# A change to a kernel

A Trainium2 kernel in Tile. Each change is traced through the code before it is run; then its result is given, and at the end why.

## The inputs

From the reference program:

~~~python
D_MODEL = 1024
BATCH = 1
SEQ = 2048
DEPTH = 1
DEC_BATCH = 1
DEC_SEQ = 512
PAST_LEN = 128
D_MIX = D_MODEL
D_RWKV = D_MIX // 2
D_ATTN = D_MIX - D_RWKV
RWKV_HEAD = 64
N_RWKV_HEADS = D_RWKV // RWKV_HEAD
ATTN_HEAD = 64
N_ATTN_HEADS = D_ATTN // ATTN_HEAD
DECAY_LORA = 64
ICLR_LORA = 64
RWKV_COLS = 4 * D_RWKV + DECAY_LORA + ICLR_LORA
ATTN_COLS = 4 * D_ATTN
D_IN = RWKV_COLS + ATTN_COLS
N_DIR = 2
GRID_W = 64
NA_ROWS = 8
NA_COLS = 16
RMS_EPS = 1e-6
LNX_EPS = 64e-5
kernel_name = 'hybrid_rwkv7_natten2d_encoder'
_first_inputs = setup_inputs
_narrow_inputs = setup_inputs
~~~

The reference program's inputs, by name, type and shape:

~~~text
x_prompt: float32 [1, 2048, 1024]
x_sample: float32 [1, 512, 1024]
norm_g: float32 [1, 1024]
w_in: float32 [1, 1024, 4224]
shift_mu: float32 [1, 2176]
w0: float32 [1, 2, 512]
w_up: float32 [1, 2, 64, 512]
a0: float32 [1, 2, 512]
a_up: float32 [1, 2, 64, 512]
k_k: float32 [1, 512]
k_a: float32 [1, 512]
r_k: float32 [1, 8, 64]
lnx_g: float32 [1, 512]
lnx_b: float32 [1, 512]
q_norm_g: float32 [1, 64]
k_norm_g: float32 [1, 64]
rpb: float32 [1, 8, 15, 31]
w_out: float32 [1, 1024, 1024]
~~~

## The kernel

This version passes the check below. Parts that the changes do not touch are left out, as marked.

~~~python
import numpy as np
import concourse.bass as bass
import concourse.bass_isa as bass_isa
import concourse.tile as tile
from concourse import mybir
F32 = mybir.dt.float32
F32R = mybir.dt.float32r
F16 = mybir.dt.float16
I32 = mybir.dt.int32
AF = mybir.ActivationFunctionType
ALU = mybir.AluOpType
AX = mybir.AxisListType
PSUM = bass.MemoryType.PSUM
DRAM = bass.MemoryType.DRAM
NTOK = 2560
NTILE = 20
# ... lines 17 to 29 left out
    before = (s < t).astype(np.float32)
# ... lines 31 to 38 left out
def bias_layout(rpb):
# ... lines 40 to 43 left out
    for name, (r0, k0, nr, rows) in kinds.items():
        per = []
        for ct in range(4):
# ... lines 47 to 50 left out
            rs = np.clip(r - 4, 0, rows - 8)
# ... lines 52 to 60 left out
def layouts(inp):
# ... lines 62 to 66 left out
        for part in (1, 0, 2, 3):
            cols.append(part * 512 + p * 128 + np.arange(128))
    wr = np.stack([w[:, c].reshape(8, 128, 128).transpose(1, 0, 2) for c in cols])
    wa = w[:, 2176:].reshape(8, 128, 4, 2, 256).transpose(2, 3, 1, 0, 4)
    mu = np.stack([a["shift_mu"][0][c] for c in cols], 1)
    up = np.concatenate([a["w_up"][0].transpose(1, 0, 2), a["a_up"][0].transpose(1, 0, 2)], 0)
# ... lines 73 to 90 left out
class Ref:
    def __init__(self, buf, steps, arr, dt):
        self.buf, self.steps, self.arr, self.dt = buf, steps, arr, dt
    @property
    def shape(self):
# ... lines 96 to 100 left out
    def rearrange(self, pat, **sizes):
        return Ref(self.buf, self.steps + (lambda a: a.rearrange(pat, **sizes),), view_rearrange(self.arr, pat, sizes),
                   self.dt)
    def to_broadcast(self, shape):
        shape = list(shape)
# ... lines 106 to 144 left out
        self.wrote, self.read, self.before, self.closed = [], [], [], False
# ... lines 146 to 149 left out
class Plan:
    ENGINES = ("tensor", "vector", "scalar", "gpsimd", "sync")
# ... lines 152 to 158 left out
    def pool(self, bufs=1, **kw):
        return PlanPool(self, self.tc.alloc_tile_pool(bufs=bufs, **kw), kw.get("space") == PSUM, bufs)
    def engine(self, name):
        return PlanEngine(self, name)
    def add(self, eng, call, args, kw):
# ... lines 164 to 173 left out
        for refs, wr in ((reads, False), (writes, True)):
# ... lines 175 to 215 left out
    def run(self):
# ... lines 217 to 237 left out
        while left:
# ... lines 239 to 246 left out
            if best is None:
                raise RuntimeError("the plan's buffers wait for each other")
# ... lines 249 to 314 left out
        self.plan, self.name = plan, name
# ... lines 316 to 319 left out
        self.plan, self.pool, self.psum, self.bufs, self.turns = plan, pool, psum, bufs, {}
    def tile(self, shape, dt, name, tag=None, bufs=None):
        tag, bufs = tag or name, bufs or self.bufs
        turn = self.turns.setdefault(tag, [])
        b = Buf(lambda: self.pool.tile(shape, dt, tag=tag, name=name, bufs=bufs), shape, dt, self.psum,
                turn[-bufs] if len(turn) >= bufs else None)
        turn.append(b)
        return b
    def release(self):
        self.pool.release()
def encoder_layer(tc, x, wr, wa, wo, ng, mu, up, w0, a0, kk, ka, rk, lg, lb, gq, gk,
                  b_top, b_mid, b_bot, b_smp, ident, mask, sgn, smask, blk, y):
    plan = Plan(tc)
    T, V, S, G, D = (plan.engine(e) for e in Plan.ENGINES)
    biases = [b_top, b_mid, b_mid, b_bot, b_smp]
    cst = plan.pool(name="cst", bufs=1)
    dr = plan.pool(name="dr", bufs=1, space=DRAM)
    ps = plan.pool(name="ps", bufs=2, space=PSUM)
    def bank(tag, n=512):
        return ps.tile([128, n], F32, tag=tag, name=tag)
    def const(src, shape, name):
        t = cst.tile(shape, F32, name=name)
        D.dma_start(t, src)
        return t
    idt = const(ident, [128, 128], "idt")
# ... lines 345 to 347 left out
    V.scalar_tensor_tensor(out=ang, in0=ngt, scalar=-1.0, in1=ngt, op0=ALU.mult, op1=ALU.max)
    hmu = cst.tile([128, 17], F32, name="hmu")
    omu = cst.tile([128, 17], F32, name="omu")
    V.tensor_scalar(out=hmu, in0=mut, scalar1=0.5, scalar2=None, op0=ALU.mult)
    V.tensor_scalar(out=omu, in0=mut, scalar1=-1.0, scalar2=1.0, op0=ALU.mult, op1=ALU.add)
    def dram(shape, name, dt=F32):
        return dr.tile(shape, dt, name=name)
    zl = [dram([128, 512], f"zl{b}") for b in range(5)]
    zrk = [[dram([2, 128, 512], f"zrk{p}_{b}") for b in range(5)] for p in range(4)]
    zvg = [[dram([2, 128, 512], f"zvg{p}_{b}") for b in range(5)] for p in range(4)]
    vtok = [[dram([2, 512, 128], f"vtok{p}_{b}") for b in range(5)] for p in range(4)]
    ssd = [[dram([2, 8, 2, 64], f"ssd{p}_{b}") for b in range(5)] for p in range(4)]
# ... lines 360 to 365 stand in the diff
        t = pool.tile([128, n], F32, tag="rst" + tag, name="rsq_t")
        V.tensor_scalar(out=r[:].bitcast(I32), in0=v[:].bitcast(I32), scalar1=1, scalar2=-1,
                        op0=ALU.logical_shift_right, op1=ALU.bitwise_xor)
        V.tensor_scalar(out=r[:].bitcast(I32), in0=r[:].bitcast(I32), scalar1=0x5F3759E0, scalar2=None, op0=ALU.add)
        for _ in range(4):
            V.tensor_tensor(out=t, in0=r, in1=r, op=ALU.mult)
            V.tensor_tensor(out=t, in0=t, in1=v, op=ALU.mult)
            V.tensor_scalar(out=t, in0=t, scalar1=-0.5, scalar2=1.5, op0=ALU.mult, op1=ALU.add)
            V.tensor_tensor(out=r, in0=r, in1=t, op=ALU.mult)
        return r
    def natural(ap):
# ... lines 377 to 389 stand in the diff
        V.reciprocal(m1[:, 2:3], m1[:, 1:2])
        gs = pool.tile([128, 8], F32, tag=tag + "gs", name="gs")
# ... lines 392 to 399 stand in the diff
    xpool = plan.pool(name="xpool", bufs=1)
    xh = [xpool.tile([128, 8, 512], F16, name=f"xh{b}") for b in range(5)]
    xl = [xpool.tile([128, 8, 512], F16, name=f"xl{b}") for b in range(5)]
    apool = plan.pool(name="apool", bufs=1)
    kT = apool.tile([128, 4, NTOK], F32, name="kT")
    vsc = apool.tile([128, 2], F32, name="vsc")
    p1 = plan.pool(name="p1", bufs=2)
    if True:
# ... lines 408 to 412 left out
        V.tensor_scalar(out=gq8, in0=gqt, scalar1=0.125, scalar2=None, op0=ALU.mult)
        for b in range(5):
            xt = [None] * 4
            ss = p1.tile([128, 4], F32, tag="ss", name="ss")
            for j in range(4):
# ... lines 418 to 420 left out
                S.activation(out=jk, in_=xt[j], func=AF.Square, accum_out=ss[:, j:j + 1])
            V.tensor_scalar(out=ss, in0=ss, scalar1=1.0 / 1024, scalar2=1e-6, op0=ALU.mult, op1=ALU.add)
            rs = rsqrt(p1, ss, 4, "x")
            V.tensor_scalar(out=rs, in0=rs, scalar1=1024.0, scalar2=None, op0=ALU.mult)
            for j in range(4):
                V.tensor_scalar(out=xt[j], in0=xt[j], scalar1=rs[:, j:j + 1], scalar2=None, op0=ALU.mult)
            for k in range(8):
                pt = bank("tr")
                for j in range(4):
# ... lines 430 to 435 stand in the diff
                V.tensor_scalar(out=vsc[:, e:e + 1], in0=m1[:, 1:2], scalar1=2.0 ** -6, scalar2=None, op0=ALU.mult)
            if kind == "g":
                hs = p1.tile([128, 1], F32, tag="hs", name="hs")
                V.tensor_scalar(out=hs, in0=m1[:, 3:4], scalar1=0.5, scalar2=None, op0=ALU.mult)
            ec = slice(256 * e, 256 * e + 256)
            for b in range(5):
# ... lines 442 to 444 left out
                for j in range(4):
                    pa = bank("acc", n=256)
                    n = 0
                    for wt, xx in ((lo, xh), (hi, xl), (hi, xh)):
                        for k in range(8):
                            T.matmul(pa, xx[b][:, k, j * 128:(j + 1) * 128], wt[:, k], start=n == 0, stop=n == 23)
                            n += 1
                    if kind in "kq":
                        S.activation(out=z[:, j], in_=pa, func=AF.Copy, scale=m1[:, 3:4])
                        sq = p1.tile([128, 256], F32, tag="sq", name="sq")
                        G.tensor_tensor(out=sq, in0=z[:, j], in1=z[:, j], op=ALU.mult)
                        V.tensor_reduce(out=ss[:, j * 4:j * 4 + 4], in_=sq[:].rearrange("p (h d) -> p h d", d=64),
                                        op=ALU.add, axis=AX.X)
                    elif kind == "v":
                        vt = p1.tile([128, 256], F32, tag="gz", name="vt", bufs=3)
                        S.activation(out=vt, in_=pa, func=AF.Copy, scale=2.0 ** -19)
                        dst = vad[b * 512:(b + 1) * 512, ec].rearrange("(r t c) e -> t r c e", t=4, c=16)
                        D.dma_start(dst[j], vt)
                    else:
                        gz = p1.tile([128, 256], F32, tag="gz", name="gz", bufs=3)
                        th = p1.tile([128, 256], F32, tag="sq", name="gth")
                        S.activation(out=gz, in_=pa, func=AF.Copy, scale=m1[:, 3:4])
                        S.activation(out=th, in_=pa, func=AF.Tanh, scale=hs)
                        V.scalar_tensor_tensor(out=gz, in0=th, scalar=1.0, in1=gz, op0=ALU.add, op1=ALU.mult)
                        D.dma_start(sgd[b][j][:, ec], gz)
                if kind in "kq":
                    V.tensor_scalar(out=ss, in0=ss, scalar1=1.0 / 64, scalar2=1e-6, op0=ALU.mult, op1=ALU.add)
                    rs = rsqrt(p1, ss, 16, "n")
                    zv = z[:].rearrange("p j (h d) -> p (j h) d", d=64)
                    V.tensor_tensor(out=zv, in0=zv, in1=rs[:, :, None].to_broadcast([128, 16, 64]), op=ALU.mult)
                    for p in range(2):
                        pt = bank("tr")
                        for j in range(4):
                            T.transpose(pt[:, j * 128:(j + 1) * 128], z[:, j, p * 128:(p + 1) * 128], idt)
                        if kind == "q":
                            qt = p1.tile([128, 512], F32, tag="qt", name="qt")
                            S.activation(out=qt, in_=pt, func=AF.Copy, scale=gq8)
                            D.dma_start(qtd[b][2 * e + p], qt)
                        else:
                            S.activation(out=natural(kT[:, 2 * e + p, b * 512:(b + 1) * 512]), in_=tiled(pt[:]),
# ... lines 485 to 561 stand in the diff
            w0c = (0, 8, 24, 32)[ct]
            vb = {}
            def vblock(g):
                if g not in vb:
                    st = p3.tile([128, 512], F32, tag="vst", name="vst", bufs=1)
                    src = vad[g * 256:(g + 1) * 256].rearrange("(r c) e -> r c e", c=64)
                    D.dma_start(st, src[:, w0c:w0c + 32])
                    h = p3.tile([128, 512], F16, tag="vh", name="vh", bufs=5)
                    l = p3.tile([128, 512], F16, tag="vl", name="vl", bufs=5)
                    S.copy(out=h, in_=st)
                    G.tensor_tensor(out=l, in0=st, in1=h, op=ALU.subtract)
                    vb[g] = (h, l)
                return vb[g]
            for rb in range(5):
# ... lines 576 to 583 left out
                po = bank("o")
                sums = p3.tile([128, 8], F32, tag="sums", name="sums")
                for h in range(8):
# ... lines 587 to 600 left out
                    pt = bank("tr")
                    for i in range(ng_):
                        T.transpose(pt[:, i * 128:(i + 1) * 128], pe[:, i * 128:(i + 1) * 128], idt)
                    ph = p3.tile([128, 512], F16, tag="ph", name="ph")
                    pl = p3.tile([128, 512], F16, tag="pl", name="pl")
                    S.copy(out=ph[:, 0:nk], in_=pt[:, 0:nk])
                    V.tensor_tensor(out=pl[:, 0:nk], in0=pt[:, 0:nk], in1=ph[:, 0:nk], op=ALU.subtract)
                    n = 0
                    for i in range(ng_):
                        vh, vl = blocks[i]
                        cs = slice(i * 128, (i + 1) * 128)
                        for pp, vv in ((pl, vh), (ph, vl), (ph, vh)):
                            T.matmul(po[:, h * 64:(h + 1) * 64], pp[:, cs], vv[:, h * 64:(h + 1) * 64],
# ... lines 614 to 622 left out
                                in1=sums[:, :, None].to_broadcast([128, 8, 64]), op=ALU.mult)
                G.tensor_tensor(out=o, in0=o, in1=sg, op=ALU.mult)
                pt = bank("tr")
                for i in range(4):
                    T.transpose(pt[:, i * 128:(i + 1) * 128], o[:, i * 128:(i + 1) * 128], idt)
                mx = p3.tile([128, 4, 128], F32, tag="o", name="amx")
                S.copy(out=mx[:].rearrange("p i q -> p (i q)"), in_=pt)
# ... lines 630 to 637 stand in the diff
    apool.release()
    xpool.release()
# ... lines 640 to 653 stand in the diff
    rkt = const3(rk, [128, 4], "rkt")
    lgt = const3(lg, [128, 4], "lgt")
    lbt = const3(lb, [128, 4], "lbt")
    mkt = const3(mask, [128, 2, 128], "mkt")
    sgt = const3(sgn, [128, 1], "sgt")
    smt = const3(smask, [128, 520], "smt")
    for t in (w0t, a0t, kat, rkt, lgt, lbt):
        V.tensor_scalar(out=t, in0=t, scalar1=0.5, scalar2=None, op0=ALU.mult)
    oka = c3.tile([128, 4], F32, name="oka")
    V.tensor_scalar(out=oka, in0=kat, scalar1=-1.0, scalar2=1.0, op0=ALU.mult, op1=ALU.add)
    rkb = c3.tile([128, 4, 128], F32, name="rkb")
    for p in range(4):
        V.tensor_scalar(out=rkb[:, p], in0=bkt, scalar1=rkt[:, p:p + 1], scalar2=None, op0=ALU.mult)
    s2s = []
    for i in range(2):
        t = c3.tile([128, 8, 65], F32, name=f"s2_{i}")
        G.memset(t[:, :, 0:1], 0.0)
        s2s.append(t)
    sts = [[], []]
    for d in range(2):
        for i in range(3):
            t = c3.tile([128, 128], F32, name=f"st{d}_{i}")
# ... lines 676 to 706 stand in the diff
        Em = p4.tile([128, 8, 65], F32, tag="Em", name="Em", bufs=1)
        flat = Em[:].rearrange("p c s -> p (c s)")
        V.tensor_tensor_scan(flat, smt, s2[:].rearrange("p c s -> p (c s)"), 0.0, ALU.mult, ALU.add)
        E = p4.tile([128, 8, 65], F32, tag="E", name="E", bufs=1)
        S.activation(out=E[:].rearrange("p c s -> p (c s)"), in_=flat, func=AF.Exp, scale=HALF_C)
# ... lines 712 to 744 stand in the diff
                l0 = 64 * h
                pa = bank3()
                for u in range(4):
                    T.matmul(pa[:, u * 128:(u + 1) * 128], both(AK[l0:l0 + 64, c + u]), both(QR[l0:l0 + 64, c + u]),
# ... lines 749 to 755 stand in the diff
                T.transpose(pt[:, u * 128:(u + 1) * 128], both(AK[:, c + u]), idt)
            S.activation(out=AT[:, c:c + 4].rearrange("p c d -> p (c d)"), in_=pt, func=AF.Copy, scale=sgt)
        return J
    def inverse(jobs):
        p = jobs[0]["p"]
        ad = dr.tile([64, 1024], F32, tag="ad", name="ad", bufs=2)
        units = lambda ap: ap.rearrange("p c h t -> p (c h) t")
        for d, J in enumerate(jobs):
            dst = ad[32 * d:32 * d + 32].rearrange("(u k) (s t) -> k s u t", k=2, t=32)
            for k in range(2):
                l0 = 32 * k
                D.dma_start(dst[k], units(J["SC"][l0:l0 + 32])[:, :, l0:l0 + 32])
        mt = p4.tile([64, 32, 32], F32, tag="mt", name="mt", bufs=1)
        D.dma_start(mt[:].rearrange("p s t -> p (s t)"), ad)
        rs = p4.tile([64, 32], F32, tag="rs", name="rs")
        for d, J in enumerate(jobs):
            D.dma_start(rs[32 * d:32 * d + 32], ssd[p][J["b"]][d].rearrange("c h (k t) -> (c h k) t", t=32))
        V.tensor_scalar(out=rs, in0=rs, scalar1=1e-24, scalar2=2.0, op0=ALU.max, op1=ALU.mult)
        V.reciprocal(rs, rs)
# ... lines 775 to 793 stand in the diff
            SU = units(SC[:])
            t_ = td[0, 32 * d:32 * d + 32].rearrange("(u k) (s t) -> k s u t", k=2, t=32)
            tt = td[1, 32 * d:32 * d + 32].rearrange("(u k) (s t) -> k s u t", k=2, t=32)
            D.dma_start(SU[0:32, :, 0:32], tt[0])
            D.dma_start(SU[32:64, :, 32:64], tt[1])
            t11 = p4.tile([32, 16, 32], F32, tag="t11", name="t11", bufs=1)
            D.dma_start(t11, t_[0])
            bs = p4.tile([64, 16, 32], F32, tag="bs", name="bs", bufs=1)
            pb = bank3("inv")
            for u in range(16):
                T.matmul(pb[32:64, 32 * u:32 * u + 32], SU[0:32, u, 32:64], t11[:, u], start=True, stop=True)
            S.activation(out=bs[32:64].rearrange("p u t -> p (u t)"), in_=pb[32:64], func=AF.Copy, scale=-1.0)
            pb = bank3("inv")
            for u in range(16):
                T.matmul(pb[0:32, 32 * u:32 * u + 32], bs[32:64, u], SU[32:64, u, 32:64], start=True, stop=True)
            S.copy(out=SU[0:32, :, 32:64], in_=pb[0:32].rearrange("p (u t) -> p u t", t=32))
            J["UV"] = UV = p4.tile([128, 8, 128], F32, tag="UV", name="UV", bufs=4)
            D.dma_start(UV[64:128], vtok[p][J["b"]][d].rearrange("(c s) d -> s c d", s=64))
# ... lines 812 to 814 left out
    def chain_chunk(J, c, yt):
        d, QR, SC, AT, UV, gt = (J[k] for k in ("d", "QR", "SC", "AT", "UV", "g"))
        last_of_job = c == (7 if d == 0 else 0)
        S0 = None if J["first"] and c == (0 if d == 0 else 7) else state[d]
# ... lines 819 to 832 left out
        zs = p4.tile([64, 128], F32, tag=f"zs{d}", name="zs")
        S.copy(out=zs, in_=pz[0:64, 0:128])
# ... lines 835 to 837 left out
        S.copy(out=UV[0:64, c], in_=pu[0:64, 0:128])
        for h in range(2):
            l0 = 64 * h
            T.matmul(pu[l0:l0 + 64, 128:192], AT[:, c, l0:l0 + 64], UV[:, c, l0:l0 + 64], start=True, stop=True)
        S1 = next_state(d)
        scale = not (d == 1 and last_of_job)
        for l, q in halves:
            src = pu[l, 128:192]
            if S0 is None:
                if scale:
                    V.tensor_scalar(out=S1[l, q], in0=src, scalar1=gt[l, gcol:gcol + 1], scalar2=None, op0=ALU.mult)
                else:
                    V.tensor_copy(S1[l, q], src)
            elif scale:
                junk = p4.tile([128, 1], F32, tag="junk", name="junk", bufs=4)
                V.tensor_tensor_reduce(out=S1[l, q], in0=src, in1=S0[l, q], scale=gt[l, gcol:gcol + 1], scalar=0.0,
                                       op0=ALU.add, op1=ALU.max, accum_out=junk[l])
            else:
                V.tensor_tensor(out=S1[l, q], in0=src, in1=S0[l, q], op=ALU.add)
        state[d] = S1
        for h in range(2):
            l0 = 64 * h
            T.matmul(pz[64:128, l0:l0 + 64], SC[:, c, h, 64:128], UV[:, c, l0:l0 + 64],
                     start=S0 is None, stop=S0 is None or h == 1)
        r0, y0 = 64 * (c % 2), (c // 2) * 128
        S.copy(out=yt[r0:r0 + 64, y0:y0 + 128], in_=pz[64:128, 0:128])
    def finish_job(J, t):
        p, b = J["p"], J["b"]
        if (p, b) not in ydone:
# ... lines 867 to 873 stand in the diff
        mean = p4.tile([128, 8], F32, tag="mean", name="mean")
        V.tensor_reduce(out=mean, in_=t3, op=ALU.add, axis=AX.X)
        V.tensor_scalar(out=mean, in0=mean, scalar1=1.0 / 64, scalar2=None, op0=ALU.mult)
        G.tensor_tensor(out=t3, in0=t3, in1=mean[:, :, None].to_broadcast([128, 8, 64]), op=ALU.subtract)
        sq = y1
        S.activation(out=sq, in_=t, func=AF.Square)
        var = p4.tile([128, 8], F32, tag="var", name="var")
        V.tensor_reduce(out=var, in_=sq[:].rearrange("p (g e) -> p g e", e=64), op=ALU.add, axis=AX.X)
        V.tensor_scalar(out=var, in0=var, scalar1=1.0 / 64, scalar2=64e-5, op0=ALU.mult, op1=ALU.add)
        rs = rsqrt(p4, var, 8, "f")
        G.tensor_tensor(out=t3, in0=t3, in1=rs[:, :, None].to_broadcast([128, 8, 64]), op=ALU.mult)
        vt = p4.tile([128, 512], F32, tag="fv", name="fv", bufs=1)
        gt = p4.tile([128, 512], F32, tag="fg", name="fg", bufs=1)
# ... lines 887 to 893 stand in the diff
            T.transpose(pt[:, j * 128:(j + 1) * 128], t[:, j * 128:(j + 1) * 128], idt)
        yn = sq
        S.activation(out=yn, in_=pt, func=AF.Identity, scale=lgt[:, p:p + 1], bias=lbt[:, p:p + 1])
        G.tensor_tensor(out=yn, in0=yn, in1=vt, op=ALU.add)
        G.tensor_tensor(out=tiled(vt[:]), in0=natural(yn[:]), in1=natural(gt[:]), op=ALU.mult)
        for j in range(4):
            D.dma_start(mixd[4 * b + j][p], vt[:, j * 128:(j + 1) * 128])
    N = len(steps)
    J = {}
    def do_prep(n):
        if n < N:
            p, bs = steps[n]
            J[n] = [prep(p, d, bs[d]) for d in range(2)]
# ... lines 907 to 918 stand in the diff
        plan.boost = 0
        for d in range(2):
# ... lines 921 to 926 stand in the diff
    ps3.release()
    ps5 = plan.pool(name="ps5", bufs=4, space=PSUM)
    p5 = plan.pool(name="p5", bufs=2)
    woh = p5.tile([128, 8, 1024], F32R, name="woh", bufs=1)
    wol = p5.tile([128, 8, 1024], F32R, name="wol", bufs=1)
    for k in range(8):
        w = p5.tile([128, 1024], F32, tag="wst", name="wst", bufs=3)
        D.dma_start(w, wo[:, k])
        S.copy(out=woh[:, k], in_=w)
        V.tensor_tensor(out=wol[:, k], in0=w, in1=woh[:, k].bitcast(F32), op=ALU.subtract)
    for i in range(NTILE):
# ... lines 938 to 944 left out
        S.copy(out=mh, in_=m)
        V.tensor_tensor(out=ml, in0=m, in1=mh[:].bitcast(F32), op=ALU.subtract)
        for n in range(2):
            pa = ps5.tile([128, 512], F32, tag="out", name="out")
            q = 0
            for a_, w_ in ((ml, woh), (mh, wol), (mh, woh)):
# ... lines 951 to 960 left out
def kernel(**inputs):
# ... lines 962 to 966 left out
    for name in IN_NAMES:
        arrays[f"in_{name}_dram"] = host[name]
        args.append(nc.dram_tensor(f"in_{name}_dram", host[name].shape, mybir.dt.from_np(host[name].dtype),
                                   kind="ExternalInput").ap())
    args.append(nc.dram_tensor("out_0_dram", (NTILE, 128, 1024), F32, kind="ExternalOutput").ap())
# ... lines 972 to 978 left out
~~~

## The check

Each version is built for the chip and then run in the instruction-level simulator with its race detector on. The run must end, and the outputs must be finite and agree with the reference within bounds. A version can fail by a data race, a semaphore race, a deadlock, NaN or inf, wrong values, a read of memory that it has not written, or a refusal by the build. The simulator fills memory that was never written with NaN and refuses most reads of bytes that still belong to an earlier tile. Tile gives a tile its slot at its first write; tiles of one tag take their slots in the order in which the code first writes them, while other ready work may be reordered; a deadlock over slots is found when the kernel is built. The race detector takes semaphore waits and drains, with what follows from them, as order. Queue order serves between TensorE's matmuls and transposes, except in the row-tile case below; on another engine it does not order a compute instruction's write after an earlier compute instruction's read, whatever the distance. It also counts as data races, when nothing orders them, two engines on one PSUM bank and 32-partition quadrant, reads included; two matmuls from different row tiles of one tiling mode into one bank and quadrant; and two Pool instructions in which different Q7 cores both read or both write the same 16 partitions, the cores being counted from each operand's start partition. A wait on an engine's compute instruction covers its earlier compute instructions. Most reads of SBUF or PSUM bytes last written under another tensor's name are refused, padding included.

## Change 1, to the kernel above

~~~diff
--- before.py
+++ after.py
@@ -360,6 +360,7 @@
     qtd = [[dram([128, 512], f"qtd{b}_{p}") for p in range(4)] for b in range(5)]
     vad = dram([NTOK, 512], "vad")
     sgd = [dram([4, 128, 512], f"sgd{b}") for b in range(5)]
+    xd = [dram([2, 128, 8, 512], f"xd{b}", F16) for b in range(5)]
     mixd = [[dram([128, 128], f"mix{i}_{k}") for k in range(8)] for i in range(NTILE)]
     def rsqrt(pool, v, n, tag):
         r = pool.tile([128, n], F32, tag="rsr" + tag, name="rsq_r")
@@ -377,13 +378,13 @@
         return ap.rearrange("p (r t c) -> p t r c", t=4, c=16)
     def tiled(ap):
         return ap.rearrange("p (t r c) -> p t r c", t=4, c=16)
-    def wprep(pool, src, n, tag):
-        w = pool.tile([128, 8, n], F32, tag=tag + "w", name="w_" + tag, bufs=2)
+    def wprep(pool, src, n, tag, stage=2, keep=2):
+        w = pool.tile([128, 8, n], F32, tag=tag + "w", name="w_" + tag, bufs=stage)
         D.dma_start(w, src)
         am = pool.tile([128, 8], F32, tag=tag + "am", name="am")
         V.tensor_reduce(out=am, in_=w, op=ALU.max, axis=AX.X, apply_absolute_value=True)
         V.tensor_tensor(out=am, in0=am, in1=ang, op=ALU.mult)
-        m1 = pool.tile([128, 4], F32, tag=tag + "m", name="m1", bufs=3)
+        m1 = pool.tile([128, 4], F32, tag=tag + "m", name="m1", bufs=keep + 1)
         V.tensor_reduce(out=m1[:, 0:1], in_=am, op=ALU.max, axis=AX.X)
         G.partition_all_reduce(m1[:, 1:2], m1[:, 0:1], 128, bass_isa.ReduceOp.max)
         V.tensor_scalar(out=m1[:, 1:2], in0=m1[:, 1:2], scalar1=1e-20, scalar2=None, op0=ALU.max)
@@ -392,8 +393,8 @@
         V.tensor_scalar(out=gs, in0=ngt, scalar1=m1[:, 2:3], scalar2=2.0 ** 14, op0=ALU.mult, op1=ALU.mult)
         V.tensor_scalar(out=m1[:, 3:4], in0=m1[:, 1:2], scalar1=2.0 ** -24, scalar2=None, op0=ALU.mult)
         V.tensor_tensor(out=w, in0=w, in1=gs[:, :, None].to_broadcast([128, 8, n]), op=ALU.mult)
-        hi = pool.tile([128, 8, n], F16, tag=tag + "h", name="hi_" + tag)
-        lo = pool.tile([128, 8, n], F16, tag=tag + "l", name="lo_" + tag)
+        hi = pool.tile([128, 8, n], F16, tag=tag + "h", name="hi_" + tag, bufs=keep)
+        lo = pool.tile([128, 8, n], F16, tag=tag + "l", name="lo_" + tag, bufs=keep)
         S.copy(out=hi, in_=w)
         G.tensor_tensor(out=lo, in0=w, in1=hi, op=ALU.subtract)
         return hi, lo, m1
@@ -430,6 +431,8 @@
                     T.transpose(pt[:, j * 128:(j + 1) * 128], xt[j][:, k * 128:(k + 1) * 128], idt)
                 S.copy(out=xh[b][:, k], in_=pt)
                 V.tensor_tensor(out=xl[b][:, k], in0=pt, in1=xh[b][:, k], op=ALU.subtract)
+            D.dma_start(xd[b][0], xh[b])
+            D.dma_start(xd[b][1], xl[b])
         for gi, kind, e in [(g, kd, e) for g, kd in ((1, "k"), (2, "v"), (0, "q"), (3, "g")) for e in range(2)]:
             hi, lo, m1 = wprep(p1, wa[gi, e], 256, "wa")
             if kind == "v":
@@ -485,77 +488,79 @@
                                          func=AF.Copy, scale=gkt)
     print("phase 1", plan.run())
     p1.release()
-    p2 = plan.pool(name="p2", bufs=2)
     kkt = cst.tile([128, 4], F32, name="kkt")
     D.dma_start(kkt, kk)
     bkt = cst.tile([128, 128], F32, name="bkt")
     D.dma_start(bkt, blk)
-    ub = p2.tile([128, NTOK + 4], F32, name="ub", bufs=1)
-    for c in (0, 2049, 2562):
-        G.memset(ub[:, c:c + 1], 0.0)
-    def ucol(b):
-        return 1 + 512 * b if b < 4 else 2050
-    def rwkv_group(gi):
-        p, part = (gi - 1) // 4, "krvg"[(gi - 1) % 4] if gi else "l"
-        hi, lo, m1 = wprep(p2, wr[gi], 128, "wr")
-        om = p2.tile([128, 1], F32, tag="om", name="om")
-        V.tensor_tensor(out=om, in0=omu[:, gi:gi + 1], in1=m1[:, 3:4], op=ALU.mult)
-        zs = {}
-        def shifted(b):
-            z = zs.pop(b)
-            c = ucol(b)
-            sm = p2.tile([128, 512], F32, tag="sm", name="sm", bufs=4)
-            G.tensor_tensor(out=sm, in0=ub[:, c - 1:c + 511], in1=ub[:, c + 1:c + 513], op=ALU.add)
-            V.scalar_tensor_tensor(out=z, in0=sm, scalar=hmu[:, gi:gi + 1], in1=z, op0=ALU.mult, op1=ALU.add)
-            if part == "l":
-                S.activation(out=z[0:64], in_=z[0:64], func=AF.Tanh)
-                D.dma_start(zl[b], z)
-            elif part == "k":
-                D.dma_start(zrk[p][b][1], z)
-                k2 = p2.tile([128, 512], F32, tag="sm", name="k2", bufs=4)
-                S.activation(out=k2, in_=z, func=AF.Square, scale=kkt[:, p:p + 1])
-                pq = bank("tr")
-                T.matmul(pq[0:2], bkt[:, 0:65:64], k2, start=True, stop=True)
-                for d in range(2):
-                    s2 = p2.tile([2, 512], F32, tag="sm", name="s2", bufs=4)
-                    dst = s2[:].rearrange("p (c s) -> p c s", s=64)
-                    V.tensor_copy(dst[:, :, ::-1] if d else dst, pq[0:2].rearrange("p (c s) -> p c s", s=64))
-                    D.dma_start(ssd[p][b][d].rearrange("c h t -> h c t"), dst)
-            elif part == "r":
-                D.dma_start(zrk[p][b][0], z)
-            elif part == "v":
-                D.dma_start(zvg[p][b][0], z)
-                for d in range(2):
-                    if d:
-                        zr = p2.tile([128, 512], F32, tag="sm", name="zr", bufs=4)
-                        V.tensor_copy(zr[:].rearrange("p (c s) -> p c s", s=64)[:, :, ::-1],
-                                      z[:].rearrange("p (c s) -> p c s", s=64))
-                        z = zr
-                    pt = bank("tr")
-                    for j in range(4):
-                        T.transpose(pt[:, j * 128:(j + 1) * 128], z[:, j * 128:(j + 1) * 128], idt)
-                    vt = p2.tile([128, 4, 128], F32, tag="sm", name="vt2", bufs=4)
-                    S.copy(out=vt[:].rearrange("p j d -> p (j d)"), in_=pt)
-                    D.dma_start(vtok[p][b][d].rearrange("(j s) d -> s j d", s=128), vt)
-            else:
-                th = p2.tile([128, 512], F32, tag="sm", name="gth2", bufs=4)
-                S.activation(out=th, in_=z, func=AF.Tanh, scale=0.5)
-                V.scalar_tensor_tensor(out=z, in0=th, scalar=1.0, in1=z, op0=ALU.add, op1=ALU.mult)
-                D.dma_start(zvg[p][b][1], z)
-        for b in range(5):
-            pa = bank("acc")
-            n = 0
-            for wt, xx in ((lo, xh), (hi, xl), (hi, xh)):
-                for k in range(8):
-                    T.matmul(pa, wt[:, k], xx[b][:, k], start=n == 0, stop=n == 23)
-                    n += 1
-            z = zs[b] = p2.tile([128, 512], F32, tag="zz", name="zz", bufs=3)
-            S.activation(out=natural(z[:]), in_=tiled(pa[:]), func=AF.Copy, scale=om)
-            S.activation(out=natural(ub[:, ucol(b):ucol(b) + 512]), in_=tiled(pa[:]), func=AF.Copy, scale=m1[:, 3:4])
-            if 0 < b < 4:
-                shifted(b - 1)
-        shifted(3)
-        shifted(4)
+    pool_keep = [5]
+    def rwkv_weights(pool, gi):
+        hi, lo, m1 = wprep(pool, wr[gi], 128, "wr", 1, pool_keep[0])
+        return {"gi": gi, "p": (gi - 1) // 4, "part": "krvg"[(gi - 1) % 4] if gi else "l", "hi": hi, "lo": lo, "m1": m1}
+    def rwkv_block(pool, take, W, b, xhb, xlb):
+        pa = take()
+        n = 0
+        for wt, xx in (("lo", xhb), ("hi", xlb), ("hi", xhb)):
+            for k in range(8):
+                T.matmul(pa, W[wt][:, k], xx[:, k], start=n == 0, stop=n == 23)
+                n += 1
+        ub = pool.tile([128, 514], F32, tag="ub", name="ub", bufs=6)
+        S.activation(out=natural(ub[:, 1:513]), in_=tiled(pa[:]), func=AF.Copy, scale=W["m1"][:, 3:4])
+        last = W.pop("last", None)
+        if last is None:
+            G.memset(ub[:, 0:1], 0.0)
+        else:
+            G.tensor_copy(ub[:, 0:1], last[:, 512:513])
+            G.tensor_copy(last[:, 513:514], ub[:, 1:2])
+            shifted(pool, take, W, b - 1, last)
+        if b < 3:
+            W["last"] = ub
+        else:
+            G.memset(ub[:, 513:514], 0.0)
+            shifted(pool, take, W, b, ub)
+    def shifted(pool, take, W, b, ub):
+        gi, p, part = W["gi"], W["p"], W["part"]
+        temp = lambda shape, name: pool.tile(shape, F32, tag="sm", name=name, bufs=4)
+        sm = temp([128, 512], "sm")
+        G.tensor_tensor(out=sm, in0=ub[:, 0:512], in1=ub[:, 2:514], op=ALU.add)
+        z = temp([128, 512], "zz")
+        S.activation(out=z, in_=ub[:, 1:513], func=AF.Copy, scale=omu[:, gi:gi + 1])
+        V.scalar_tensor_tensor(out=z, in0=sm, scalar=hmu[:, gi:gi + 1], in1=z, op0=ALU.mult, op1=ALU.add)
+        if part == "l":
+            S.activation(out=z[0:64], in_=z[0:64], func=AF.Tanh)
+            D.dma_start(zl[b], z)
+        elif part == "k":
+            D.dma_start(zrk[p][b][1], z)
+            k2 = temp([128, 512], "k2")
+            S.activation(out=k2, in_=z, func=AF.Square, scale=kkt[:, p:p + 1])
+            pq = take()
+            T.matmul(pq[0:2], bkt[:, 0:65:64], k2, start=True, stop=True)
+            s2 = pool.tile([2, 2, 512], F32, tag="ssq2", name="s2", bufs=1)
+            for d in range(2):
+                dst = s2[:, d].rearrange("p (c s) -> p c s", s=64)
+                V.tensor_copy(dst[:, :, ::-1] if d else dst, pq[0:2].rearrange("p (c s) -> p c s", s=64))
+                D.dma_start(ssd[p][b][d].rearrange("c h t -> h c t"), dst)
+        elif part == "r":
+            D.dma_start(zrk[p][b][0], z)
+        elif part == "v":
+            D.dma_start(zvg[p][b][0], z)
+            for d in range(2):
+                if d:
+                    zr = temp([128, 512], "zr")
+                    V.tensor_copy(zr[:].rearrange("p (c s) -> p c s", s=64)[:, :, ::-1],
+                                  z[:].rearrange("p (c s) -> p c s", s=64))
+                    z = zr
+                pt = take()
+                for j in range(4):
+                    T.transpose(pt[:, j * 128:(j + 1) * 128], z[:, j * 128:(j + 1) * 128], idt)
+                vt = temp([128, 4, 128], "vt2")
+                S.copy(out=vt[:].rearrange("p j d -> p (j d)"), in_=pt)
+                D.dma_start(vtok[p][b][d].rearrange("(j s) d -> s j d", s=128), vt)
+        else:
+            th = temp([128, 512], "gth2")
+            S.activation(out=th, in_=z, func=AF.Tanh, scale=0.5)
+            V.scalar_tensor_tensor(out=z, in0=th, scalar=1.0, in1=z, op0=ALU.add, op1=ALU.mult)
+            D.dma_start(zvg[p][b][1], z)
+    p2 = plan.pool(name="p2", bufs=2)
     p3 = plan.pool(name="p3", bufs=2)
     def attention():
         for ct in range(4):
@@ -630,8 +635,10 @@
                 for i in range(4):
                     D.dma_start(mixd[4 * rb + ct][4 + i], mx[:, i])
     attention()
-    for gi in range(17):
-        rwkv_group(gi)
+    Ws = [rwkv_weights(p2, gi) for gi in range(5)]
+    for b in (4, 0, 1, 2, 3):
+        for W in Ws:
+            rwkv_block(p2, lambda: bank("acc"), W, b, xh[b], xl[b])
     print("phase 2", plan.run())
     p3.release()
     p2.release()
@@ -640,14 +647,14 @@
     ps.release()
     ps3 = plan.pool(name="ps3", bufs=2, space=PSUM)
     c3 = plan.pool(name="c3", bufs=1)
+    NJ, NAK, RK, NY = 4, 1, 1, 3
     p4 = plan.pool(name="p4", bufs=2)
     def bank3(tag="acc"):
-        return ps3.tile([128, 512], F32, tag=tag, name="b_" + tag, bufs={"z": 3, "u": 2, "acc": 2, "inv": 1}[tag])
+        return ps3.tile([128, 512], F32, tag=tag, name="b_" + tag, bufs={"z": 2, "u": 2, "acc": 2, "inv": 1, "in": 1}[tag])
     def const3(src, shape, name):
         t = c3.tile(shape, F32, name=name)
         D.dma_start(t, src)
         return t
-    upt = const3(up, [128, 2, 512], "upt")
     w0t = const3(w0, [128, 8], "w0t")
     a0t = const3(a0, [128, 8], "a0t")
     kat = const3(ka, [128, 4], "kat")
@@ -676,31 +683,34 @@
             G.memset(t, 0.0)
             sts[d].append(t)
     turn = [0, 0]
+    bd = [[dram([2, 128, 512], f"bd{p}_{b}") for b in range(5)] for p in range(4)]
     yd = [[dram([128, 512], f"yd{p}_{b}") for b in range(5)] for p in range(4)]
     steps = []
     for p in range(4):
+        steps.append((p, (4, 4)))
         for i in range(4):
             steps.append((p, (i, 3 - i)))
-        steps.append((p, (4, 4)))
     cnt = [0]
-    bsum, ydone, state = {}, set(), {}
+    ydone, state = set(), {}
     chunks = lambda ap: ap.rearrange("p (c s) -> p c s", s=64)
     def prep(p, d, b):
         J = {"p": p, "d": d, "b": b, "first": b in ((0, 4), (3, 4))[d]}
-        rt = p4.tile([128, 8, 64], F32, tag="rt", name="rt")
-        kt = p4.tile([128, 8, 64], F32, tag="kt", name="kt")
+        rt = p4.tile([128, 8, 64], F32, tag="rt", name="rt", bufs=RK)
+        kt = p4.tile([128, 8, 64], F32, tag="kt", name="kt", bufs=RK)
+        upt = p4.tile([128, 128], F32, tag="upt", name="upt")
+        D.dma_start(upt, up[:, d, p * 128:(p + 1) * 128])
         lw = p4.tile([128, 512], F32, tag="lw", name="lw", bufs=1)
         D.dma_start(lw, zl[b])
         D.dma_start(kt, chunks(zrk[p][b][1]))
         D.dma_start(rt, chunks(zrk[p][b][0]))
         i = 4 * d + p
         pw = bank3()
-        T.matmul(pw, upt[0:64, d, p * 128:(p + 1) * 128], lw[0:64], start=True, stop=True)
+        T.matmul(pw, upt[0:64], lw[0:64], start=True, stop=True)
         s2 = s2s[cnt[0] % 2]
         cnt[0] += 1
         S.activation(out=s2[:, :, 1:65], in_=chunks(pw[:]), func=AF.Tanh, scale=0.5, bias=w0t[:, i:i + 1])
         pb = bank3()
-        T.matmul(pb, upt[64:128, d, p * 128:(p + 1) * 128], lw[64:128], start=True, stop=True)
+        T.matmul(pb, upt[64:128], lw[64:128], start=True, stop=True)
         tha = p4.tile([128, 8, 64], F32, tag="tha", name="tha", bufs=1)
         S.activation(out=tha, in_=chunks(pb[:]), func=AF.Tanh, scale=0.5, bias=a0t[:, i:i + 1])
         V.tensor_scalar(out=s2[:, :, 1:65], in0=s2[:, :, 1:65], scalar1=1.0, scalar2=None, op0=ALU.add)
@@ -712,33 +722,26 @@
         S.activation(out=flat, in_=flat, func=AF.Exp, scale=-HALF_C)
         J["g"] = gt = p4.tile([128, 8], F32, tag="gt", name="gt", bufs=6)
         G.tensor_copy(gt, Em[:, :, 64])
-        kkr = p4.tile([128, 8, 64], F32, tag="kkr", name="kkr", bufs=1)
-        S.activation(out=kkr, in_=kt, func=AF.Copy, scale=kkt[:, p:p + 1])
-        kka = p4.tile([128, 8, 64], F32, tag="kka", name="kka", bufs=1)
-        V.scalar_tensor_tensor(out=kka, in0=tha, scalar=1.0, in1=kkr, op0=ALU.add, op1=ALU.mult)
+        J["QR"] = QR = p4.tile([128, 8, 2, 64], F32, tag="QR", name="QR", bufs=NJ)
+        AK = p4.tile([128, 8, 2, 64], F32, tag="AK", name="AK", bufs=NAK)
+        K = AK[:, :, 1, ::-1] if d else AK[:, :, 1]
+        S.activation(out=QR[:, :, 0], in_=kt[:, :, ::-1] if d else kt, func=AF.Copy, scale=kkt[:, p:p + 1])
+        V.scalar_tensor_tensor(out=AK[:, :, 0], in0=tha[:, :, ::-1] if d else tha, scalar=1.0, in1=QR[:, :, 0],
+                               op0=ALU.add, op1=ALU.mult)
         S.activation(out=tha, in_=tha, func=AF.Identity, scale=kat[:, p:p + 1], bias=oka[:, p:p + 1])
         kd = kt
         G.tensor_tensor(out=kd, in0=kt, in1=tha, op=ALU.mult)
-        J["QR"] = QR = p4.tile([128, 8, 2, 64], F32, tag="QR", name="QR", bufs=6)
-        AK = p4.tile([128, 8, 2, 64], F32, tag="AK", name="AK", bufs=2)
         if d == 0:
-            G.tensor_tensor(out=QR[:, :, 0], in0=kkr, in1=Em[:, :, 0:64], op=ALU.mult)
-            G.tensor_tensor(out=AK[:, :, 0], in0=kka, in1=E[:, :, 1:65], op=ALU.mult)
-            G.tensor_tensor(out=AK[:, :, 1], in0=kd, in1=E[:, :, 1:65], op=ALU.mult)
-            G.tensor_tensor(out=QR[:, :, 1], in0=rt, in1=Em[:, :, 1:65], op=ALU.mult)
+            at_q, at_a, at_k, at_r = Em[:, :, 0:64], E[:, :, 1:65], E[:, :, 1:65], Em[:, :, 1:65]
         else:
-            G.tensor_tensor(out=QR[:, :, 0, ::-1], in0=kkr, in1=E[:, :, 1:65], op=ALU.mult)
-            G.tensor_tensor(out=AK[:, :, 0, ::-1], in0=kka, in1=Em[:, :, 0:64], op=ALU.mult)
-            G.tensor_tensor(out=AK[:, :, 1, ::-1], in0=kd, in1=Em[:, :, 0:64], op=ALU.mult)
-            G.tensor_tensor(out=QR[:, :, 1], in0=rt, in1=E[:, :, 0:64], op=ALU.mult)
-        if (p, b) not in bsum:
-            bsum[p, b] = t = p4.tile([128, 512], F32, tag="bsum", name="bsum", bufs=7)
-            G.tensor_tensor(out=chunks(t[:]), in0=rt, in1=kd, op=ALU.mult)
-        else:
-            t = chunks(bsum[p, b][:])
-            G.tensor_tensor(out=rt, in0=rt, in1=kd, op=ALU.mult)
-            G.tensor_tensor(out=t, in0=t, in1=rt, op=ALU.add)
-        J["SC"] = SC = p4.tile([128, 8, 2, 128], F32, tag="SC", name="SC", bufs=6)
+            at_q, at_a, at_k, at_r = E[:, :, 64:0:-1], Em[:, :, 63::-1], Em[:, :, 0:64], E[:, :, 0:64]
+        G.tensor_tensor(out=QR[:, :, 0], in0=QR[:, :, 0], in1=at_q, op=ALU.mult)
+        G.tensor_tensor(out=AK[:, :, 0], in0=AK[:, :, 0], in1=at_a, op=ALU.mult)
+        G.tensor_tensor(out=K, in0=kd, in1=at_k, op=ALU.mult)
+        G.tensor_tensor(out=QR[:, :, 1], in0=rt, in1=at_r, op=ALU.mult)
+        G.tensor_tensor(out=rt, in0=rt, in1=kd, op=ALU.mult)
+        D.dma_start(bd[p][b][d], rt[:].rearrange("p c s -> p (c s)"))
+        J["SC"] = SC = p4.tile([128, 8, 2, 128], F32, tag="SC", name="SC", bufs=NJ)
         both = lambda ap: ap.rearrange("p a s -> p (a s)")
         for c in range(0, 8, 4):
             for h in range(2):
@@ -749,7 +752,7 @@
                              start=True, stop=True)
                 V.tensor_tensor(out=SC[:, c:c + 4, h], in0=pa[:].rearrange("p (u t) -> p u t", t=128),
                                 in1=mkt[:, d, None, :].to_broadcast([128, 4, 128]), op=ALU.mult)
-        J["AT"] = AT = p4.tile([128, 8, 128], F32, tag="AT", name="AT", bufs=6)
+        J["AT"] = AT = p4.tile([128, 8, 128], F32, tag="AT", name="AT", bufs=NJ)
         for c in range(0, 8, 4):
             pt = bank3()
             for u in range(4):
@@ -775,19 +778,20 @@
         nrs = p4.tile([64, 32], F32, tag="nrs", name="nrs")
         V.tensor_scalar(out=nrs, in0=rs, scalar1=-1.0, scalar2=None, op0=ALU.mult)
         X = p4.tile([64, 32, 32], F32, tag="X", name="X", bufs=1)
-        tmp = p4.tile([64, 32, 32], F32, tag="tmp", name="tmp", bufs=1)
+        tmp = p4.tile([64, 256], F32, tag="tmp", name="tmp", bufs=1)
         bc = lambda ap, n, m: ap.to_broadcast([64, n, m])
         G.tensor_tensor(out=X, in0=mt[:].rearrange("p s t -> p t s"), in1=bc(nrs[:, :, None], 32, 32), op=ALU.mult)
         for i in range(1, 31):
             n = 31 - i
-            V.tensor_tensor(out=tmp[:, 0:n, 0:i], in0=bc(X[:, i + 1:32, i:i + 1], n, i),
+            prod = tmp[:, 0:n * i].rearrange("p (s t) -> p s t", t=i)
+            V.tensor_tensor(out=prod, in0=bc(X[:, i + 1:32, i:i + 1], n, i),
                             in1=bc(X[:, i:i + 1, 0:i], n, i), op=ALU.mult)
-            V.tensor_tensor(out=X[:, i + 1:32, 0:i], in0=X[:, i + 1:32, 0:i], in1=tmp[:, 0:n, 0:i], op=ALU.add)
+            V.tensor_tensor(out=X[:, i + 1:32, 0:i], in0=X[:, i + 1:32, 0:i], in1=prod, op=ALU.add)
         G.memset(X[:].rearrange("p s t -> p (s t)")[:, 0:1024:33], 1.0)
-        G.tensor_tensor(out=tmp, in0=X, in1=bc(rs[:, None, :], 32, 32), op=ALU.mult)
         G.tensor_tensor(out=mt[:].rearrange("p s t -> p t s"), in0=X, in1=bc(rs[:, None, :], 32, 32), op=ALU.mult)
+        G.tensor_tensor(out=X, in0=X, in1=bc(rs[:, None, :], 32, 32), op=ALU.mult)
         td = dr.tile([2, 64, 1024], F32, tag="td", name="td", bufs=2)
-        D.dma_start(td[0], tmp[:].rearrange("p s t -> p (s t)"))
+        D.dma_start(td[0], X[:].rearrange("p s t -> p (s t)"))
         D.dma_start(td[1], mt[:].rearrange("p s t -> p (s t)"))
         for d, J in enumerate(jobs):
             SC = J["SC"]
@@ -867,7 +871,7 @@
             ydone.add((p, b))
             D.dma_start(yd[p][b], t)
             return
-        y1 = p4.tile([128, 512], F32, tag="fy", name="fy", bufs=2)
+        y1 = p4.tile([128, 512], F32, tag="fy", name="fy", bufs=1)
         D.dma_start(y1, yd[p][b])
         G.tensor_tensor(out=t, in0=t, in1=y1, op=ALU.add)
         t3 = t[:].rearrange("p (g e) -> p g e", e=64)
@@ -887,7 +891,10 @@
         D.dma_start(vt, zvg[p][b][0])
         D.dma_start(gt, zvg[p][b][1])
         pb = bank3("inv")
-        T.matmul(pb, rkb[:, p], bsum.pop((p, b)), start=True, stop=True)
+        rd = p4.tile([128, 2, 512], F32, tag="rd", name="rd", bufs=1)
+        D.dma_start(rd, bd[p][b].rearrange("d p s -> p d s"))
+        V.tensor_tensor(out=rd[:, 0], in0=rd[:, 0], in1=rd[:, 1], op=ALU.add)
+        T.matmul(pb, rkb[:, p], rd[:, 0], start=True, stop=True)
         V.tensor_tensor(out=vt, in0=pb, in1=vt, op=ALU.mult)
         pt = bank3("inv")
         for j in range(4):
@@ -907,12 +914,27 @@
     def do_inverse(n):
         if n < N:
             inverse(J[n])
+    pool_keep[0] = 4
+    feeds = [(p, b) for p in range(1, 4) for b in (4, 0, 1, 2, 3)]
+    Wp = {}
+    def feed(n):
+        if n >= len(feeds):
+            return
+        p, b = feeds[n]
+        if p not in Wp:
+            Wp[p] = [rwkv_weights(p4, 1 + 4 * p + j) for j in range(4)]
+        xx = p4.tile([128, 2, 8, 512], F16, tag="xx", name="xx", bufs=1)
+        D.dma_start(xx[:, 0], xd[b][0])
+        D.dma_start(xx[:, 1], xd[b][1])
+        for W in Wp[p]:
+            rwkv_block(p4, lambda: bank3("in"), W, b, xx[:, 0], xx[:, 1])
     do_prep(0)
     do_inverse(0)
+    feed(0)
     do_prep(1)
     for n in range(N):
         plan.boost = 3000
-        ys = [p4.tile([128, 512], F32, tag="yt", name="yt", bufs=4) for _ in range(2)]
+        ys = [p4.tile([128, 512], F32, tag="yt", name="yt", bufs=NY) for _ in range(2)]
         for c in range(8):
             chain_chunk(J[n][0], c, ys[0])
             chain_chunk(J[n][1], 7 - c, ys[1])
@@ -921,6 +943,7 @@
             finish_job(J[n][d], ys[d])
         do_inverse(n + 1)
         do_prep(n + 2)
+        feed(n + 1)
     print("phase 3", plan.run())
     p4.release()
     c3.release()
~~~

### Trace

1. Hunks in order.
 - `xd`: five F16 DRAM tiles, stored from `xh`/`xl` in phase 1.
 - `wprep`: buffer counts become `stage` and `keep`.
 - `rwkv_group` becomes `rwkv_weights`, `rwkv_block` and `shifted`. `ub` is now a [128,514] tile with 6 slots, `sm` has 4 slots, and `ssq2` is new.
 - Phase 2 handles only `gi` 0 to 4.
 - Phase 3 PSUM tags: z goes from 3 to 2, and `in` (1) is new.
 - `upt` is loaded per job. The (4,4) step comes first. `kkr`, `kka` and `bsum` are removed, and `bd` and `rd` are new.
 - QR, SC and AT have 4 slots, AK has 1, `yt` has 3. `tmp` shrinks to [64,256].
 - `feed` makes groups 5 to 16 during phase 3.

2. `xd`. Are both halves written before `feed` reads them? `D.dma_start(xd[b][0], xh[b])` and its `xl` twin follow the `k` loop that fills all eight slices of each. The reads are in the third `plan.run()`. Shapes match: [128,8,512] F16 on both sides and in `xx[:, 0]`. `xpool.release()` comes after these reads of `xh`, and Tile makes the semaphores.

3. `wprep`. Phase 1 calls with the defaults, so `m1` keeps 3 buffers and `hi`/`lo` keep 2. In phase 2 `keep` is 5, and five weight sets are live at once: 5 `hi`, 5 `lo`, 6 `m1`. In phase 3 `keep` is 4, and the four sets of p=2 are written only after p=1's b=3 block in code order, so slots are freed by readers already issued. The single `wrw` slot is freed by `S.copy(out=hi...)` and the `lo` subtraction, both inside the same call.

4. Sequence edges, run by hand. For b=4, `last` is None, so column 0 is cleared; since 4 is not below 3, column 513 is cleared and block 4 is shifted. For b=0, column 0 is cleared and `W["last"]=ub`. For b=1, column 0 takes `last[:, 512:513]`, `last[:, 513:514]` takes this block's column 1, then block 0 is shifted. For b=3, block 2 is shifted, then column 513 is cleared and block 3 is shifted. Every one of the 514 columns is written before `in1=ub[:, 2:514]` reads it. Scaling: `ub` holds m1[3]·pa and z takes `omu`·ub, which equals the old `om`·pa.

5. Can `ub` deadlock with 6 slots? Phase 2 creates tiles 0–4 for b=4, 5–9 for b=0, 10–14 for b=1. Tile 10 needs tile 4, finished in its own b=4 call. Tile 11 needs tile 5, last read in `shifted` of the preceding call. Thus six suffice for five groups, and four groups are easier.

6. Tag `sm`. Part v takes sm, zz, vt2, zr, vt2. The fifth waits for `sm`, whose last reader is the `scalar_tensor_tensor` that makes z. Part k takes three, and `s2` sits in its own `ssq2` tile; both halves are written separately and read by their own DMA. That closes with no cycle.

7. PSUM. The phase 3 banks are 2+2+2+1+1 = 8, the whole of PSUM. Tag `in` has one bank: `pa` is last read by the activation into `ub`, and the later `take()` in `shifted` writes only after that in code order. In `finish_job` `pb` is read by `V.tensor_tensor(out=vt, in0=pb...` before `pt` starts. With two z banks, each chunk's `pz` finishes in its own `chain_chunk`, at the copy into `yt`. The middle of that function is left out, but its last printed read of `pz` is that copy.

8. Is the data in DRAM before `prep` asks? Step 5 is (1,(4,4)), prepared at n=3; it needs feed 0, called before the loop. Step 6 is (1,(0,3)), prepared at n=4; it needs blocks 0 and 3, finished by feeds 2 and 4, the latter called at n=3. Step 11, prepared at n=9, needs feed 9, called at n=8. Step 16, prepared at n=14, needs feed 14, called at n=13. Each producer is earlier in code order.

9. Step order and state. (4,4) precedes (0,3), and `first` is true for b=4 and for 0 (d=0) and 3 (d=1), so `S0` is None at both starts. `yd`: in (4,4) d=0 stores and d=1 finishes; (0,3) and (1,2) store, (2,1) and (3,0) finish. `bd[p][b]` has both halves by then, since each job's `prep` stores its own half.

10. Reversed products for d=1. The old form gave QR0[s] = kkr[63−s]·E[64−s]; now `kt[:, :, ::-1]` times `E[:, :, 64:0:-1]` gives the same. AK0[s] was kka[63−s]·Em[63−s]; `Em[:, :, 63::-1]` agrees. AK0 reads QR0 before QR0 is multiplied in place, and `tha` is overwritten only after that read. K is written through the reversed view from unreversed inputs, as before. These Pool operands are all in SBUF and start at partition 0.

11. `inverse`. The largest product is n·i = 15·16 = 240, within 256. `mt` is made from X before X is scaled in place, and `td[0]` then takes X. The values are unchanged.

12. Job slots. Preps 0 and 1 fill four QR, SC and AT slots; prep n+2 follows chain n. `yt` tile 2n+3 needs tile 2n, read for the last time in `finish_job`, which precedes the next step's tiles. One AK suffices because its readers are in its own `prep`. The code order itself satisfies every slot wait, so no cycle exists.

13. Space in phase 3, bytes per partition.
 - p4, job tiles: rt, kt, upt, lw, tha 9216; Em, E 4160; gt 192; QR 16384; AK 4096; SC 32768; AT 16384; UV 16384.
 - p4, inverse and finish: mt, X 8192; rs, nrs 512; tmp 1024; t11, bs 4096; zs 2048; junk 128; yt 6144; fy, fv, fg 6144; rd 4096; small 256.
 - p4, feed: wrw 4096; small 288; wrh, wrl 16384; xx 16384; ub 12480; sm 8192; ssq2 4096.
 - p4 total: 194144. c3 adds about 12640 and the printed `cst` names about 1408, giving 208192.

 The Trainium skill's SBUF page gives about 208 KiB usable, so about 4,600 bytes remain. Left-out lines could add small constants.

14. Space in phase 2. `p2` goes from about 40 to about 48 KiB beside 80 KiB of `xpool` and 40 KiB of `kT`. Part of p3 is left out, so no total can be formed.

15. `bd[p][b].rearrange("d p s -> p d s")` calls `rearrange` on a whole buffer, where other lines write `[:]` first. Whether that class has the method lies in left-out lines. The access itself is sound: DRAM side permuted, 128 partitions, contiguous last dimension.

16. Weighing. No certain fault appears. The riskiest new access is `feed`'s production of `zrk`, `ssd` and `vtok` inside phase 3; `feed(n + 1)` after `do_prep(n + 2)`, with `feed(0)` ahead, closes it. Remaining doubt is SBUF space and the unseen buffer class. The forecast is that the version should pass.

Verdict before the run: it passes the check (chance of passing: 73 in 100).

### Result

The version passed the check.

## Why change 1 passed

A near version produced NaN or inf:

~~~text
NonfiniteError: zrk1_0_14704 has 65536 nan elements, 100%
~~~

From that version to this one (the hunks that bear on the fault; 8 others are left out):

~~~diff
--- before.py
+++ after.py
@@ -683,17 +684,20 @@
             sts[d].append(t)
     turn = [0, 0]
+    bd = [[dram([2, 128, 512], f"bd{p}_{b}") for b in range(5)] for p in range(4)]
     yd = [[dram([128, 512], f"yd{p}_{b}") for b in range(5)] for p in range(4)]
     steps = []
     for p in range(4):
+        steps.append((p, (4, 4)))
         for i in range(4):
             steps.append((p, (i, 3 - i)))
-        steps.append((p, (4, 4)))
     cnt = [0]
-    bsum, ydone, state = {}, set(), {}
+    ydone, state = set(), {}
     chunks = lambda ap: ap.rearrange("p (c s) -> p c s", s=64)
     def prep(p, d, b):
         J = {"p": p, "d": d, "b": b, "first": b in ((0, 4), (3, 4))[d]}
-        rt = p4.tile([128, 8, 64], F32, tag="rt", name="rt")
-        kt = p4.tile([128, 8, 64], F32, tag="kt", name="kt")
+        rt = p4.tile([128, 8, 64], F32, tag="rt", name="rt", bufs=RK)
+        kt = p4.tile([128, 8, 64], F32, tag="kt", name="kt", bufs=RK)
+        upt = p4.tile([128, 128], F32, tag="upt", name="upt")
+        D.dma_start(upt, up[:, d, p * 128:(p + 1) * 128])
         lw = p4.tile([128, 512], F32, tag="lw", name="lw", bufs=1)
         D.dma_start(lw, zl[b])
@@ -914,10 +915,25 @@
         if n < N:
             inverse(J[n])
+    pool_keep[0] = 4
+    feeds = [(p, b) for p in range(1, 4) for b in (4, 0, 1, 2, 3)]
+    Wp = {}
+    def feed(n):
+        if n >= len(feeds):
+            return
+        p, b = feeds[n]
+        if p not in Wp:
+            Wp[p] = [rwkv_weights(p4, 1 + 4 * p + j) for j in range(4)]
+        xx = p4.tile([128, 2, 8, 512], F16, tag="xx", name="xx", bufs=1)
+        D.dma_start(xx[:, 0], xd[b][0])
+        D.dma_start(xx[:, 1], xd[b][1])
+        for W in Wp[p]:
+            rwkv_block(p4, lambda: bank3("in"), W, b, xx[:, 0], xx[:, 1])
     do_prep(0)
     do_inverse(0)
+    feed(0)
     do_prep(1)
     for n in range(N):
         plan.boost = 3000
-        ys = [p4.tile([128, 512], F32, tag="yt", name="yt", bufs=4) for _ in range(2)]
+        ys = [p4.tile([128, 512], F32, tag="yt", name="yt", bufs=NY) for _ in range(2)]
         for c in range(8):
             chain_chunk(J[n][0], c, ys[0])
@@ -928,4 +944,5 @@
         do_inverse(n + 1)
         do_prep(n + 2)
+        feed(n + 1)
     print("phase 3", plan.run())
     p4.release()
~~~

The riskiest move is making `zrk`, `zvg`, `vtok` and `ssd` for p = 1 to 3 inside phase 3. Phase 2 now builds only `for gi in range(5)`: the `l` group and p = 0. The lines that keep it right are `feed(0)` before the loop and `feed(n + 1)` in it, over 15 `feeds`. The tightest case is step 6, `(1, (0, 3))`, prepared at n = 4. It needs block 0, shifted in feed 2, and block 3, shifted in feed 4, called at n = 3. Steps 11 and 16 are prepared at n = 9 and 14, and their last feeds, 9 and 14, run at n = 8 and 13.

The near version has no `feed`, and no printed hunk touches phase 2, which builds only five groups. Nothing writes group p = 1. Its step order puts `(p, (0, 3))` first, so p = 1 starts at b = 0, the tile the message names: `zrk1_0`, with 65536 = 128·512 NaN elements, one of its two slices. The reader is likely `D.dma_start(kt, chunks(zrk[p][b][1]))`, the first of the two loads. The deciding rule comes from the check: unwritten memory holds NaN. Tile orders accesses that exist; it cannot supply a missing producer.

On a chip. No chip run of this version is shown, and a pass in the simulator leaves that open.

The trace in hindsight. The forecast was right. Step 8 decided it: for steps 5, 6, 11 and 16 it found the feed that must come first and its place before the `prep` that reads its blocks, and step 16 named the `feed` calls as the closing lines. Recounted: 194144 + 12640 + 1408 = 208192 bytes, about 4,600 under about 212,800; eight PSUM banks; largest product 240 of 256. Step 7 rested partly on the left-out middle of `chain_chunk`, step 13 on constants not printed, step 14 on the left-out part of p3, step 15 on an unseen class. The pass settles the space in both phases, the two z banks and the whole-buffer `rearrange`.

To carry over. When a change moves part of a producer loop into a later phase, list every block the consumers load and find the call that finishes it, including blocks completed one trip late, before the first load.
